# A change to a kernel

A Trainium2 kernel in raw Bass. Each change is traced through the code before it is run; then its result is given, and at the end why.

## The inputs

From the reference program:

~~~python
D_MODEL = 1024
BATCH = 1
SEQ = 256
DEPTH = 2
N_EVEN = (DEPTH + 1) // 2
N_ODD = DEPTH // 2
DN_ALPHA = (2.0 * DEPTH) ** 0.25
DN_BETA = (8.0 * DEPTH) ** -0.25
LN_EPS = 1e-5
NEG = -1e30
Q_BLOCK = 128
GM_WIDTH = D_MODEL // 2
GM_GROUPS = 4
GM_GROUP_DIM = GM_WIDTH // GM_GROUPS
GM_CHUNK = 128
MLA_HEADS = 8
MLA_NOPE = 64
MLA_ROPE = 32
MLA_V = 64
MLA_Q_RANK = D_MODEL // 4
MLA_KV_RANK = D_MODEL // 8
ROPE_BASE = 10000.0
AB_IN = 2 * GM_WIDTH + MLA_Q_RANK + MLA_KV_RANK + MLA_ROPE
AB_MIX = GM_WIDTH + MLA_HEADS * MLA_V
AB_SPLITS = (GM_WIDTH, 2 * GM_WIDTH, 2 * GM_WIDTH + MLA_Q_RANK,
             2 * GM_WIDTH + MLA_Q_RANK + MLA_KV_RANK)
NSA_HEADS = 16
NSA_GROUPS = 2
NSA_HPG = NSA_HEADS // NSA_GROUPS
NSA_DH = 64
NSA_CMP_LEN = 32
NSA_CMP_STRIDE = 16
NSA_CMP_HIDDEN = 256
NSA_SEL_LEN = 64
NSA_TOPK = 8
NSA_SEL_QBLOCK = 64
NSA_WINDOW = 512
NSA_BRANCHES = 3
NSA_KV = NSA_GROUPS * NSA_DH
C_MIX = NSA_HEADS * NSA_DH
NSA_FORCE = 1e4
MOE_GROUPS = 4
def setup_inputs(seed=0):
    out = dict(first_inputs(seed))
    for name, value in second_inputs(seed + 1).items():
        if name != "x":
            out[name + "_2"] = value
    return out
def setup_inputs(seed=0):
    import zlib
    import numpy as np
    out = dict(_drawn_inputs(seed))
    spreads = {}
    factors = {'ab_gm_ln_b': 7.038,
     'ab_mla_q_norm': 5.566,
     'ab_mla_kv_norm': 3.625,
     'c_cmp_pos': 3.972,
     'c_gate_b': 5.108,
     'moe_b_rg': 5.027,
     'moe_b_re': 5.488,
     'norm_mix_2': 7.652,
     'norm_ffn_2': 3.483,
     'attn_q_norm_2': 8.0,
     'attn_k_norm_2': 8.0,
     'moe_b_rg_2': 7.678,
     'moe_b_re_2': 6.547,
     'final_norm_2': 2.834}
    for name, (base, spread) in spreads.items():
        noise = np.random.default_rng([zlib.crc32(name.encode()), seed]).standard_normal(out[name].shape)
        drawn = base * np.exp(spread * noise) if base else spread * noise
        out[name] = __import__('jax').numpy.asarray(drawn.astype(out[name].dtype))
    for name, factor in factors.items():
        out[name] = (out[name] * factor).astype(out[name].dtype)
    return out
~~~

## The kernel

This version passes the check below. Parts that the changes do not touch are left out, as marked.

~~~python
from contextlib import ExitStack
import numpy as np
import concourse.bass as bass
from concourse import mybir
F32 = mybir.dt.float32
I32 = mybir.dt.int32
ALU = mybir.AluOpType
ACT = mybir.ActivationFunctionType
AX = mybir.AxisListType
P = 128
D = 1024
TOK = 256
TT = TOK // P
KC = D // P
# ... lines 15 to 35 left out
class Phase:
    def __init__(self, kind, layer, fn=0):
        self.kind, self.layer, self.fn = kind, layer, fn
        self.slot0 = 0
# ... lines 40 to 44 left out
    def slots(self):
        if self.kind == "moe":
            return ROUNDS * moe_slots(self.fn)
        return {"ab": 6, "nsa": 20, "mod": 0, "gqa": 18, "fourier": 2}[self.kind]
# ... lines 49 to 63 left out
ROWS_BY = {"gqa": 16, "fourier": 26}
def rows_before(moe, g):
    return sum(len(ns) for m in MOD_ROWS for h, ns in MOD_ROWS[m].items() if (m, h) < (moe, g))
class Place:
    def __init__(self, slot, use, after):
        self.slot, self.use, self.after = slot, use, after
def ring_places(plan):
    places = []
    last = {}
    uses = [0] * DEEP
    for ph in plan:
        if ph.kind == "moe":
            own = sorted(range(RING), key=lambda i: last.get(i, -1))
# ... lines 77 to 80 left out
        else:
            order = sorted(range(RING), key=lambda i: last.get(i, -1))
        rest = [i for i in order if i not in RETIRED.get(ph.moe, ())] if ph.kind == "moe" else order
        for n in range(ph.slots()):
            i = order[n] if n < len(order) else rest[(n - len(order)) % len(rest)]
            uses[i] += 1
            places.append(Place(i, uses[i], last.get(i)))
# ... lines 88 to 91 left out
def build_model(nc, a, out, plan):
    at = ring_places(plan)
    with ExitStack() as ctx:
# ... lines 95 to 100 left out
        XT = sb("XT", [P, KC, TOK])
# ... lines 102 to 107 left out
        early_rows = sb("early", [P, D])
# ... lines 109 to 118 left out
        before = sb("before", [P, P])
# ... lines 120 to 128 left out
        acc = ctx.enter_context(nc.psum_tensor("acc", [P, TT, D], F32))
# ... lines 130 to 134 left out
        full = [sem(f"slot{i}_full") for i in range(DEEP)]
# ... lines 136 to 156 left out
        S = {}
# ... lines 158 to 168 left out
        def slot(q):
            i = at[q].slot
            return ring[:, i, :] if i < RING else lent[i - RING]
        def slot_wait(eng, q):
            eng.wait_ge(full[at[q].slot], FILL * at[q].use)
# ... lines 174 to 176 left out
        def slot_fill(sp, q, parts):
            slot_free(sp, q)
            for dst, src in parts:
                sp.dma_start(dst, src).then_inc(full[at[q].slot], 16)
# ... lines 181 to 196 left out
        def source(ph):
            return X if ph.kind in ("ab", "nsa") or (ph.kind == "moe" and ph.fn == FN1) else HM
# ... lines 199 to 202 left out
        def input_wait(eng, ph, t=TT - 1):
# ... lines 204 to 217 left out
        def transpose_tensor(pe, src, ph):
            for t in range(TT):
                if ph.kind == "nsa":
# ... lines 221 to 276 left out
        def ln_vector(dve, ph, link, mixed=False):
# ... lines 278 to 366 left out
        m_xg = XT[:, :, 0:P]
# ... lines 368 to 373 left out
        m_yg = XT[:, :, P:TOK]
# ... lines 375 to 409 left out
        def router_tensor(pe, ph):
            src = source(ph)
            for t in range(TT):
# ... lines 413 to 421 left out
                for k in range(KC):
                    last = nc.tensor.matmul(pa[:, t, 0:NG + NE], XT[:, k, t * P:(t + 1) * P], wr[:, k, :], start=(k == 0), stop=(k == KC - 1))
# ... lines 424 to 503 left out
        def whole_sync(sp, ph, g):
            names = moe_names(ph)
            for i in range(moe_slots(ph.fn)):
                q = ph.slot0 + g * moe_slots(ph.fn) + i
                if at[q].after is None and at[q].slot >= RING:
                    lent_wait(sp, ph, at[q].slot)
                slot_free(sp, q)
                if across(ph.fn, g, i):
                    w, half, u = across(ph.fn, g, i)
                    src = names[w][g * SIDE:(g + 1) * SIDE].rearrange("j (h p u r) f -> h u p j (r f)", h=ph.fn // FN1, p=P, u=2)[half, u]
                    sp.dma_start(slot(q).rearrange("p (j f) -> p j f", j=SIDE), src).then_inc(full[at[q].slot], FILL)
# ... lines 515 to 517 left out
                sp.dma_start(slot(q).rearrange("p (j f) -> p j f", j=2), src).then_inc(full[at[q].slot], FILL)
        def lent_wait(sp, ph, i):
# ... lines 520 to 522 left out
            else:
                sp.wait_ge(s_out, mixer.out0 + mixer.nout)
                if mixer.kind == "nsa":
                    for n in (MODC - 2, MODC - 1):
                        sp.wait_ge(rows_moved[n % 2], rows_count(0, n))
        def round_sync(sp, ph, g, wait_free, fills, slot_of, inc):
            gate, up, down = moe_names(ph)
# ... lines 530 to 533 left out
            for i in range(n):
                dst = slot_of(i)
                wait_free(i)
                if i < n - n_down:
                    for m, w in enumerate((gate, up)):
# ... lines 539 to 547 left out
        def across_up_tensor(fn, rows, s0, bank, wait_full, free, slot_of, n, at_half=None):
# ... lines 549 to 626 left out
        def round_tensor(pe, ph, r, t, wait_full, free, slot_of, whole=False, g=None):
# ... lines 628 to 746 left out
        def moe_sync(sp, ph):
# ... lines 748 to 754 left out
            with sp.If(more > 0):
                sp.wait_ge(freed, ph.slot0 + PASS_AT * n)
# ... lines 757 to 766 left out
        def moe_tensor(pe, ph):
            n = moe_slots(ph.fn)
            router_tensor(pe, ph)
            def main_round(g):
                q = ph.slot0 + g * n
                round_tensor(pe, ph, R[0], g + ROUNDS * ph.moe, lambda i: slot_wait(pe, q + i), (freed, 1),
                             lambda i: slot(q + i), whole=True, g=g)
# ... lines 774 to 789 left out
        def moe_other(eng, ph, body):
            n = moe_slots(ph.fn)
            up = n - ph.fn // P
            def main_round(g):
                body(R[0], g + ROUNDS * ph.moe, g,
                     lambda e: e.wait_ge(freed, ph.slot0 + g * n + up - 2),
                     lambda e: e.wait_ge(freed, ph.slot0 + g * n + up),
                     lambda e: e.wait_ge(freed, ph.slot0 + g * n + n))
# ... lines 798 to 840 left out
        MODC = 6 * D // 512
# ... lines 842 to 848 left out
        part_copied, row_ps, row_copied = sem("part_copied"), sem("row_ps"), sem("row_copied")
        bias_loaded = sem("bias_loaded")
        rows_moved = [sem(f"rows_moved{i}") for i in range(2)]
        def rows_count(layer, n):
            done = 0
            for l in range(layer + 1):
                for m in range(n % 2, MODC if l < layer else n + 1, 2):
                    done += 32 if l == 0 and m < CTXC else 16
            return done
        def d_part(n, early):
            if early is None:
                return early_rows[:, n % 2 * 512:(n % 2 + 1) * 512]
            return work[:, 5120 + n % 2 * 512:5632 + n % 2 * 512] if n >= early else XT[:, 2 * (n % 2):2 * (n % 2) + 2, :].rearrange("p k c -> p (k c)")
        def w_mod_sync(sp, ph, layer):
            w = a["w_mod_2"][layer]
            for n in range(MODC):
                q = ph.slot_mod + n
                dst = slot(q).rearrange("p (k c) -> p k c", k=KC)
# ... lines 867 to 873 left out
        def between(block, ph, layer, early):
            def step(eng, i):
                n = early + i // 2
                if i % 2 and n < MODC:
                    block(eng, ph, layer, n, early)
            return step
        def block_tensor(pe, ph, layer, n, early):
            if n == 0:
                pe.wait_ge(cond_silu, layer + 1)
            else:
                pe.wait_ge(part_copied, MODC * layer + n)
            q = ph.slot_mod + n
            slot_wait(pe, q)
            w = slot(q).rearrange("p (k c) -> p k c", k=KC)
# ... lines 888 to 892 left out
        def block_scalar(act, ph, layer, n, early):
            act.wait_ge(freed, ph.slot_mod + n + 1)
            if n >= 2:
                act.wait_ge(rows_moved[n % 2], rows_count(layer, n - 2))
            nc.scalar.copy(d_part(n, early), d_bank).then_inc(part_copied, 1)
        def rows_pool(pool, layer, early):
            if layer:
                pool.wait_ge(row_ps, MODC + CTXC)
            pool.dma_start(mod_rows[64:64 + MODC, :], a["b_mod_2"][layer].rearrange("(n c) -> n c", c=512)).then_inc(bias_loaded, 16)
            for n in range(MODC):
                pool.wait_ge(part_copied, MODC * layer + n + 1)
                part = d_part(n, early)
# ... lines 905 to 907 left out
        flat_xt = XT[:, 0:4, :].rearrange("p k c -> p (k c)")
        def rows_tensor(pe, ph, g):
            blocks = MOD_ROWS.get(ph.moe, {}).get(g, ())
            if blocks:
                layer = int(ph.moe > 1)
                pe.wait_ge(bias_loaded, 16 * (layer + 1))
                for n in (MODC - 2, MODC - 1):
# ... lines 915 to 917 left out
        def rows_done(pe, ph, g):
            if g in MOD_ROWS.get(ph.moe, {}):
                pe.wait_ge(row_copied, rows_before(ph.moe, g) + 2)
        def rows_scalar(act, ph, g):
            blocks = MOD_ROWS.get(ph.moe, {}).get(g, ())
            if (ph.moe, g) == (1, 2):
                act.wait_ge(freed, ph.slot0 + 7)
            if (ph.moe, g) == (1, 6):
                act.wait_ge(cx_ready, 1)
            if (ph.moe, g) == (2, 1):
                act.wait_ge(freed, ph.slot0 + DEEP)
            for i, n in enumerate(blocks):
                act.wait_ge(row_ps, rows_before(ph.moe, g) + i + 1)
                dst = mod[:, n * 512:(n + 1) * 512] if n < MODC else c_mod[:, (n - MODC) * 512:(n - MODC + 1) * 512]
# ... lines 932 to 978 left out
        def stream_sync(sp, w, q0, n, kk, width):
            for i in range(n):
                dst = slot(q0 + i)[:, 0:kk * width].rearrange("p (k c) -> p k c", k=kk)
                src = weights_of(w, slice(0, width), kk, i)
                h = kk // 2
                slot_fill(sp, q0 + i, [(dst[:, 0:h, :], src[:, 0:h, :]), (dst[:, h:kk, :], src[:, h:kk, :])])
# ... lines 985 to 991 left out
        s_gated, s_out = sem("gated_inverse"), sem("heads_copied")
        def s_banks(i):
            return (pa, pb)[i % 2]
        CAUSAL = dict(e=t_e, more_blocks=None, width=lambda i: 6 * P, rows=[(0, 0, P), (P, 2, TOK)], blocks=[(0, 0), (P, P), (2 * P, 512), (3 * P, 512 + P), (512, TOK), (512 + P, 512 + TOK)])
        WHOLE = dict(e=t_e, more_blocks=None, width=lambda i: 8 * P, rows=[(0, 0, 512)], blocks=[(b * P, b * P) for b in range(8)])
        def pair_rows(v, lo, w):
            return v.rearrange("p (u c) -> p u c", u=2)[:, :, lo:lo + w]
        def att_tensor(pe, ph, sp):
            n0, n = ph.att0, ph.natt
            for i in range(n + 3):
                if i < n:
                    if i >= 2:
                        pe.wait_ge(s_exp, n0 + i - 1)
                    for dst, lhs, rhs, *first in sp["scores"](i, s_banks(i)):
                        last = nc.tensor.matmul(dst, lhs, rhs, start=first != [False], stop=True, skip_group_check=bool(first))
                    last.then_inc(s_done, 1)
                j = i - 2
                if 0 <= j < n:
                    pe.wait_ge(s_norm, n0 + j + 1)
                    if j >= 1:
                        pe.wait_ge(s_ptc, n0 + j)
                    for dst, src in sp["blocks"]:
                        last = nc.tensor.transpose(acc[:, 1, dst:dst + P], sp["e"][:, j % 2, src:src + P], ident[:, :])
                    if sp["more_blocks"]:
                        last = sp["more_blocks"](pe, j, last)
                    last.then_inc(s_pt, 1)
                j = i - 3
                if j >= 0:
                    pe.wait_ge(s_ptc, n0 + j + 1)
                    done = j // sp["per_pair"]
                    if j % sp["per_pair"] == 0 and done:
                        pe.wait_ge(s_out, ph.out0 + ph.nout - n // sp["per_pair"] + done)
                    for dst, lhs, rhs, first, end in sp["values"](j, sp["pt"][:, j % 2, :]):
                        last = nc.tensor.matmul(dst, lhs, rhs, start=first, stop=end, skip_group_check=True)
                    last.then_inc(s_pv, 1)
                if sp["extra"]:
                    sp["extra"](pe, i)
        def att_scalar(act, ph, sp):
            n0, n = ph.att0, ph.natt
            for i in range(n + 3):
# ... lines 1032 to 1050 left out
                if j >= 0 and j % sp["per_pair"] == sp["per_pair"] - 1:
                    act.wait_ge(s_pv, n0 + j + 1)
                    to, heads = sp["out"](j // sp["per_pair"])
                    nc.scalar.copy(to, heads).then_inc(s_out, 1)
                if sp["extra"]:
                    sp["extra"](act, i)
        def att_vector(dve, ph, sp):
            n0, n = ph.att0, ph.natt
            v = nc.vector
            for i in range(n + 1):
                if i < n:
                    dve.wait_ge(s_done, n0 + i + 1)
                    flat = s_banks(i)[:, :, :].rearrange("p a c -> p (a c)")
                    if sp["masked"]:
# ... lines 1065 to 1068 left out
                        dve.wait_ge(s_masked, ph.masked0 + i + 1)
                    if i >= 2:
                        dve.wait_ge(s_exp, n0 + i - 1)
                    for lo, k, width in sp["rows"]:
                        last = v.tensor_reduce(t_m[:, i % 2, k:k + 2], pair_rows(flat, lo, width), AX.X, ALU.max, negate=True)
                    last.then_inc(s_max, 1)
                j = i - 1
                if j >= 0:
                    dve.wait_ge(s_exp, n0 + j + 1)
                    sums = t_s[:, j % 2, 0:2 * len(sp["rows"])]
                    v.reciprocal(sums, sums).then_inc(s_sumr, 1)
                    dve.wait_ge(s_sumr, n0 + j + 1)
                    if sp["gate"]:
                        sums = sums.rearrange("p (t u) -> p t u", u=2)
                        v.tensor_tensor(sums, sums, sp["gate"](j), ALU.mult).then_inc(s_gated, 1)
                        dve.wait_ge(s_gated, j + 1)
                    for lo, k, width in sp["rows"]:
                        x = pair_rows(sp["e"][:, j % 2, :], lo, width)
                        last = v.tensor_tensor(x, x, bc(t_s[:, j % 2, k:k + 2].unsqueeze(2), [P, 2, width]), ALU.mult)
# ... lines 1088 to 1106 stand in the diff
                                            start=(c == 0), stop=(c == KC - 1))
                    if c == 3 and h == 1:
                        last.then_inc(freed, 1)
                if h == 0:
                    last.then_inc(mix_half, 1)
            last.then_inc(freed, 1)
            pe.wait_ge(freed, q0 + 2)
            pe.sem_inc(mix_done, 1)
        NH, HD, NKV = 16, 64, 4
        NKEY = 2 * TOK
        area = Area(work)
        g_k = area.take(4, NKV, 2, HD)
        g_v = area.take(4, NKV * HD)
        g_hct = area.take(KC, TOK)
        g_q = g_hct
        g_tmp = area.take(D)
        g_cx = area.take(TT, D)
        area.at = 8480
        g_root = area.take(48)
# ... lines 1126 to 1136 left out
        def gqa_spec(extra=None, extra_vector=None):
            def scores(i, banks):
# ... lines 1139 to 1142 left out
            def values(i, weights):
# ... lines 1144 to 1148 left out
            def out(n):
                t, pair = 2 * n // PAIRS, 2 * n % PAIRS
                return XT[:, pair:pair + 2, t * P:(t + 1) * P], acc[:, 0, 0:TOK].rearrange("p (n c) -> p n c", c=P)
            return dict(WHOLE, scores=scores, values=values, masked=False, gate=None, per_pair=2, extra=extra, extra_vector=extra_vector,
                        out=out, pt=work[:, 0:2048].rearrange("p (a c) -> p a c", a=2))
        BLOCK_AT = {i: n for n, i in enumerate([1, 2, 3, 4, *range(7, MODC + 3)])}
# ... lines 1155 to 1157 left out
        def gqa_sync(sp, ph):
            stream_sync(sp, a["attn_w_qkv_2"][0], ph.slot0, 4, 2, D + 2 * NKV * HD)
            w_mod_sync(sp, ph, 1)
            stream_sync(sp, a["attn_w_o_2"][0], ph.slot_mod + MODC, 2, 4, D)
# ... lines 1162 to 1169 left out
        def gqa_tensor(pe, ph):
            def w_of(k):
                return slot(ph.slot0 + k // 2)[:, 0:3072].rearrange("p (k c) -> p k c", k=2)[:, k % 2, :]
            pe.wait_ge(R[0]["y_copied"], 2 * ROUNDS * 2 + START)
            for k in range(KC):
                if k % 2 == 0:
                    slot_wait(pe, ph.slot0 + k // 2)
# ... lines 1177 to 1183 left out
            for k in range(KC):
                for t in range(TT):
                    last = nc.tensor.matmul(acc[:, 0, t * 512:(t + 1) * 512], XT[:, k, t * P:(t + 1) * P], w_of(k)[:, D:D + 512],
                                            start=(k == 0), stop=(k == KC - 1))
            last.then_inc(kv_done, 1)
            for k in range(KC):
                for h in range(2):
                    last = nc.tensor.matmul(acc[:, 1, h * 512:(h + 1) * 512], XT[:, k, 0:P], w_of(k)[:, h * 512:(h + 1) * 512],
# ... lines 1192 to 1199 left out
            for k in range(KC):
                for h in range(2):
                    last = nc.tensor.matmul(acc[:, 0, h * 512:(h + 1) * 512], XT[:, k, P:TOK], w_of(k)[:, h * 512:(h + 1) * 512],
# ... lines 1203 to 1205 left out
            pe.wait_ge(q_ready, 1)
            for c in range(KC):
                last = nc.tensor.transpose(acc[:, 1, c * P:(c + 1) * P], HM[:, 0, c * P:(c + 1) * P], ident[:, :])
            last.then_inc(qt_ps, 1)
            pe.wait_ge(kt_copied, 2)
            pe.wait_ge(qt_copied, 2)
            pe.wait_ge(q_copied, TT)
            def extra(pe, i):
                if i in BLOCK_AT:
                    if i == 7:
                        pe.wait_ge(qt_copied, 4)
                    block_tensor(pe, ph, 1, BLOCK_AT[i], None)
                if i in TURN_AT:
                    h = TURN_AT[i]
                    if h == 0:
                        pe.wait_ge(part_copied, MODC + 4)
                        pe.wait_ge(q_ready, 2)
                    else:
                        pe.wait_ge(qt_copied, 3)
# ... lines 1225 to 1232 stand in the diff
                act.wait_ge(h_ready, TT * moe.lnh + t + 1)
                square_scalar(act, X[:, t, :], 32 + t, spare_bank, tile_squares)
            act.wait_ge(kv_done, 1)
            for t in range(TT):
                nc.scalar.copy(g_k[:, 2 + t, :, 0, :], pa[:, t, 0:256].rearrange("p (j e) -> p j e", j=NKV)).then_inc(cx_kv, 1)
                nc.scalar.copy(g_v[:, 2 + t, :], pa[:, t, 256:512]).then_inc(cx_kv, 1)
            transpose_scalar(act, ph.xt, XT)
            cond_scalar(act, ph, 1)
            act.wait_ge(q_done, 1)
            nc.scalar.activation(g_sq[0], acc[:, 1, :], ACT.Square).then_inc(q_squared, 1)
            nc.scalar.copy(HM[:, 0, :], acc[:, 1, :]).then_inc(q_copied, 1)
            act.wait_ge(kt_ps, 1)
            nc.scalar.copy(g_kt[:, 0:2, :], pa[:, :, :]).then_inc(kt_copied, 1)
            nc.scalar.copy(g_kt[:, 2:4, :], pb[:, :, :]).then_inc(kt_copied, 1)
            act.wait_ge(freed, ph.slot0 + 4)
            nc.scalar.activation(g_sq[1], acc[:, 0, :], ACT.Square).then_inc(q_squared, 1)
            nc.scalar.copy(HM[:, 1, :], acc[:, 0, :]).then_inc(q_copied, 1)
            act.wait_ge(qt_ps, 1)
            nc.scalar.mul(g_q[:, 0:4, 0:P], acc[:, 1, 0:512].rearrange("p (k c) -> p k c", c=P), HD ** -0.5).then_inc(qt_copied, 1)
            def extra(act, i):
                if i in BLOCK_AT:
                    block_scalar(act, ph, 1, BLOCK_AT[i], None)
                if i in TURN_AT:
                    turned, to = second_heads(TURN_AT[i])
                    act.wait_ge(qt_ps, 2 + TURN_AT[i])
                    nc.scalar.mul(to, turned, HD ** -0.5).then_inc(qt_copied, 1)
            att_scalar(act, ph, gqa_spec(extra))
        def gqa_vector(dve, ph, link):
# ... lines 1261 to 1264 left out
            transpose_vector(dve, ph.xt, XT)
# ... lines 1266 to 1321 left out
            def extra(dve, i):
                if i == 0:
                    rstd_wait(dve)
                    dve.wait_ge(q_copied, TT)
                    link(scale(1))
                elif i <= 3:
                    rotate(heads(1), 1, 0, (i - 1,))
                    if i == 3:
                        dve.sem_inc(q_ready, 1)
            att_vector(dve, ph, gqa_spec(extra_vector=extra))
# ... lines 1332 to 1347 left out
        def fourier_sync(sp, ph):
            stream_sync(sp, a["fourier_w_o_2"][0], ph.slot0, 2, 4, D)
        def ahead_pool(pool, ph):
            if plan[ph.i + 1].layer == 0:
                pool.wait_ge(freed, ph.slot0 + 6)
                pool.dma_start(g_cx, a["ctx_2"][0].rearrange("(t p) d -> p t d", p=P)).then_inc(cx_loaded, 16)
            else:
                pool.wait_ge(cx_ready, 1)
                for n in (MODC - 2, MODC - 1):
# ... lines 1357 to 1369 left out
            next_router_pool(pool, ph)
            tile_pows(pool, RMS_EPS)
        def fourier_tensor(pe, ph):
            pe.wait_ge(f_loaded, 32)
            for t in range(TT):
                pe.wait_ge(h_half, TT * (ph.h - 1) + t + 1)
                for c in range(KC):
                    if c == KC // 2:
                        input_wait(pe, ph, t)
                    to = (pa, pb)[c // 4][:, c // 2 % 2, c % 2 * TOK:(c % 2 + 1) * TOK]
                    last = nc.tensor.matmul(to, HM[:, t, c * P:(c + 1) * P], f_tab[:, t, 0:TOK],
                                            start=(t == 0 and c % 2 == 0), stop=(t == 1), skip_group_check=True)
                    if t == 1 and c % 2:
                        last.then_inc(f_ps, 1)
            for g in range(KC // 2):
                pe.wait_ge(f_copied, g + 1)
                for c in range(2 * g, 2 * g + 2):
                    for s, n, at_ in ((0, EVEN, 0), (1, ODD, EVEN)):
                        for i in range(2):
# ... lines 1389 to 1395 stand in the diff
                nc.scalar.copy(f_a[:, 2 * g:2 * g + 2, :], (pa, pb)[g // 2][:, g % 2, :].rearrange("p (c n) -> p c n", c=2)).then_inc(f_copied, 1)
        def fourier_vector(dve, ph, link):
            v = nc.vector
            for t in range(TT):
                modulate_vector(dve, link, 0, t, TT * (ph.h - 1) + t + 1, plan[ph.i - 2])
            for g in range(KC // 2):
                dve.wait_ge(f_done, g + 1)
                both = acc[:, g // 2, g % 2 * 512:(g % 2 + 1) * 512].rearrange("p (c n) -> p c n", c=2)
                even, odd = both[:, :, 1:P], both[:, :, EVEN:TOK]
                to = XT[:, 2 * g:2 * g + 2, :]
                v.tensor_copy(to[:, :, 0:EVEN:P], both[:, :, 0:EVEN:P])
                v.tensor_copy(f_odd[:, g], odd).then_inc(f_turned, 1)
                dve.wait_ge(f_turned, g + 1)
                for c in range(2):
                    v.tensor_tensor(to[:, c, 1:P], even[:, c], f_odd[:, g, c], ALU.subtract)
                    last = v.tensor_tensor(to[:, c, TOK - 1:P:-1], even[:, c], f_odd[:, g, c], ALU.add)
                last.then_inc(s_out, 1)
            mixed_vector(dve, ph, link)
        NM, NOPE, ROPE, MV = 8, 64, 32, 64
        HQ = NOPE + ROPE
        GW = D // 2
        NGM = GW // P
# ... lines 1418 to 1423 left out
        b_u = wide.take(NGM, TOK)
# ... lines 1425 to 1430 left out
        b_bs = area.take(NGM, P)
        area.at = 8720
        b_wst = area.take(NGM, P)
# ... lines 1434 to 1445 left out
        b_wuk = hm.take(NM * NOPE)
        b_wuv = hm.take(NM * MV)
        b_posi = hm.take(TT).bitcast(I32)
        area = Area(work)
        area.at = 6144
        b_rot = area.take(2, 512)
        b_ws = area.take(NGM, P)
        b_mask = area.take(P)
        B_EARLY, B_SMALL = 5, 6
        b_early, b_small = sem("mla_tables_loaded"), sem("mla_small_loaded")
        mla_done = sem("mla_tensor_done")
        MLA = {n: i + 1 for i, n in enumerate("lat_done ws_ps v_done latt_ps u_half uq_done uk_done gm_ps b_qkt up_done b_kt_ps".split())}
        gelu_v, k_read, q_turned, vals_copied = sem("gelu_v_ready"), sem("keys_read"), sem("mla_queries_turned"), sem("values_copied")
        pad_cleared = sem("padding_cleared")
        ws_ready = sem("mixing_ready")
        ang_ready, trig_ready, gelu_ready = sem("angles_ready"), sem("trig_ready"), sem("gelu_ready")
        vn_ready, gm_read = sem("gmlp_normed"), sem("gmlp_read")
        lat_ready, latt_copied = sem("latents_ready"), sem("latents_t_copied")
        up_copied = sem("up_copied")
# ... lines 1465 to 1471 stand in the diff
                        yield banks[:, u, 2 * t * P:(2 * t + 1) * P], ident[:, :], causal[:, :], t == 0
                for t in range(TT):
                    for u in range(2):
                        w = (t + 1) * P
                        yield banks[:, u, t * P:t * P + w], b_qt[:, 2 * i + u, t * P:(t + 1) * P], b_kt[:, 2 * i + u, 0:w], False
            def values(i, weights):
                for t in range(TT):
                    for u in range(2):
# ... lines 1480 to 1486 stand in the diff
            sp.wait_ge(b_small, 16 * B_SMALL)
            stream_sync(sp, a["ab_w_o"][0], ph.slot0 + 4, 2, 4, D)
        def ab_pool(pool, ph):
            pool.wait_ge(consts, CONSTS)
            nc.gpsimd.memset(b_qt[HQ:P, :, :], 0.0).then_inc(pad_cleared, 1)
            pool.wait_ge(pad_cleared, 1)
            nc.gpsimd.memset(b_kt[HQ:P, :, :], 0.0).then_inc(pad_cleared, 1)
            pool.wait_ge(pad_cleared, 2)
            pow_pool(pool, slice(2, 6))
            pow_pool(pool, slice(0, 2))
            pool.wait_ge(vn_ready, 1)
            gain_pool(pool, ph.ln, a["ln1_g"][0], a["ln1_b"][0])
            next_router_pool(pool, ph)
            tile_pows(pool, None)
        def ab_tensor(pe, ph):
            transpose_tensor(pe, X, ph)
            pe.wait_ge(xt_ready, 4 * (ph.xt + 1))
            def w_of(k):
                return slot(ph.slot0 + k // 2)[:, 0:2 * AB_IN].rearrange("p (k c) -> p k c", k=2)[:, k % 2, :]
            def mixing_in(h):
                for k in range(KC):
                    for m in (2 * h, 2 * h + 1):
                        last = nc.tensor.matmul(pa[:, h, (m % 2) * TOK:(m % 2 + 1) * TOK], w_of(k)[:, m * P:(m + 1) * P], XT[:, k, :],
# ... lines 1510 to 1513 left out
            for k in range(KC):
                if k % 2 == 0:
                    slot_wait(pe, ph.slot0 + k // 2)
                for t in range(TT):
                    last = nc.tensor.matmul(acc[:, t, 512:512 + LAT], XT[:, k, t * P:(t + 1) * P], w_of(k)[:, 2 * GW:AB_IN],
# ... lines 1519 to 1521 left out
            for g in range(NGM):
# ... lines 1523 to 1525 left out
            for k in range(KC):
                for t in range(TT):
                    last = nc.tensor.matmul(acc[:, t, 0:GW], XT[:, k, t * P:(t + 1) * P], w_of(k)[:, GW:2 * GW],
# ... lines 1529 to 1552 left out
            for g in range(NGM):
                for n in range(TT):
                    last = nc.tensor.matmul(pb[:, g // 2, (g % 2) * TOK + n * P:(g % 2) * TOK + (n + 1) * P],
                                            b_v[:, n, g * P:(g + 1) * P], b_wst[:, g, :], start=True, stop=True)
            last.then_inc(mla_done, 1)
            pe.wait_ge(q_turned, 1)
            for h in range(NM):
                for t in range(TT):
                    at = (h % 4) * TOK + t * P
                    last = nc.tensor.transpose(acc[0:HQ, h // 4, at:at + P], b_q[:, t, h, :], ident[:, :])
            last.then_inc(mla_done, 1)
            pe.wait_ge(gelu_ready, 1)
            for t in range(TT):
                last = nc.tensor.matmul(pa[:, t, :], b_latt[:, 2, t * P:(t + 1) * P], b_wuv, start=True, stop=True)
            last.then_inc(mla_done, 1)
            for bank, free in ((pb, gm_read), (pa, vals_copied)):
                pe.wait_ge(free, 1)
                for h in range(4):
                    for t in range(TT):
                        at = (h % 2) * TOK + t * P
                        last = nc.tensor.transpose(bank[0:HQ, h // 2, at:at + P], b_k[:, t, (h if bank is pa else 4 + h), :], ident[:, :])
# ... lines 1574 to 1581 stand in the diff
                    (b_ws, a["ab_gm_ws"][0].rearrange("g t s -> t g s")),
                    (b_qg, a["ab_mla_q_norm"][0].partition_broadcast(P)), (b_kvg, a["ab_mla_kv_norm"][0].partition_broadcast(P))):
                act.dma_start(dst, src).then_inc(b_early, 16)
            slot_wait(act, ph.slot0 + 3)
            for dst, src in (
                    (b_wuq, a["ab_mla_w_uq"][0].rearrange("(c p) n -> p c n", p=P)),
                    (b_wuk, a["ab_mla_w_uk"][0]), (b_wuv, a["ab_mla_w_uv"][0]),
                    (b_bs, a["ab_gm_bs"][0].partition_broadcast(P)),
                    (gain[:, 0:GW], a["ab_gm_ln_g"][0].partition_broadcast(P)), (gain[:, GW:D], a["ab_gm_ln_b"][0].partition_broadcast(P))):
                act.dma_start(dst, src).then_inc(b_small, 16)
            act.wait_ge(ang_ready, 1)
            nc.scalar.activation(b_sin, b_ang[:, 0, :, :], ACT.Sin)
            nc.scalar.activation(b_cos, b_ang[:, 1, :, :], ACT.Sin).then_inc(trig_ready, 1)
            act.wait_ge(mla_done, MLA["v_done"])
            for t in range(TT):
                last = nc.scalar.activation(b_v[:, t, :], acc[:, t, 0:GW], ACT.Gelu_apprx_tanh)
            last.then_inc(gelu_v, 1)
            act.wait_ge(mla_done, MLA["latt_ps"])
            nc.scalar.copy(b_latt, pb[:, :, :].rearrange("p a (m c) -> p (a m) c", m=2)[:, 0:3, :]).then_inc(latt_copied, 1)
# ... lines 1601 to 1607 left out
            act.wait_ge(freed, ph.slot0 + 4)
# ... lines 1609 to 1617 left out
            att_scalar(act, ph, ab_spec())
        def ab_vector(dve, ph, link):
            v = nc.vector
            for n in range(4):
                dve.wait_ge(xt_ps, 4 * ph.xt + n + 1)
                v.tensor_copy(*turned_half(XT, n // 2, n % 2)).then_inc(xt_ready, 1)
# ... lines 1624 to 1639 left out
            link(v.tensor_tensor(b_wst, pb[:, 1, :].rearrange("p (g t) -> p g t", g=NGM), bc(b_mask.unsqueeze(1), [P, NGM, P]), ALU.mult))
# ... lines 1641 to 1700 left out
            y = XT[:, 0:NGM, :]
            link(v.tensor_tensor(y.rearrange("p g (n t) -> p g n t", n=TT), pb[:, :, :].rearrange("p a (m n t) -> p (a m) n t", m=2, n=TT),
                                 bc(b_bs.unsqueeze(2), [P, NGM, TT, P]), ALU.add))
# ... lines 1704 to 1706 left out
            dve.sem_inc(s_out, 1)
            dve.wait_ge(mla_done, MLA["b_kt_ps"])
            v.tensor_copy(b_kt[0:HQ, 4:8, :], pb[0:HQ, :, :].rearrange("p a (h c) -> p (a h) c", h=2)).then_inc(b_qktc, 1)
            att_vector(dve, ph, ab_spec())
            ln_vector(dve, ph, link, mixed=True)
        SH, SG, SD = 16, 2, 64
# ... lines 1713 to 1749 left out
        def nsa_spec(extra=None, extra_vector=None):
            def scores(i, banks):
# ... lines 1752 to 1766 left out
            def values(i, weights):
# ... lines 1768 to 1779 left out
            return dict(CAUSAL, scores=scores, values=values, more_blocks=more_blocks, width=lambda i: (6 + i % 2 * 2) * P, masked=True,
                        per_pair=2, extra=extra, extra_vector=extra_vector, out=lambda n: (XT[:, n, :], acc[:, 0, 0:TOK]),
                        pt=work[:, 9200:11248].rearrange("p (a c) -> p a c", a=2),
                        gate=lambda i: n_gate[:, :, (i % 2 + 1) * SH + i // 2 * 2:(i % 2 + 1) * SH + i // 2 * 2 + 2])
        def nsa_sync(sp, ph):
            for i, w in enumerate((a["c_w_ck1"][0], a["c_w_cv1"][0])):
                stream_sync(sp, w, ph.slot0 + i, 1, CC, HID)
            stream_sync(sp, a["c_w_in"][0], ph.slot0 + 2, 4, 2, C_IN)
            w_mod_sync(sp, ph, 0)
            stream_sync(sp, a["c_w_o"][0], ph.slot_mod + MODC, 2, 4, D)
# ... lines 1790 to 1811 left out
        def nsa_tensor(pe, ph):
            transpose_tensor(pe, X, ph)
            pe.wait_ge(xt_ready, 4 * (ph.xt + 1))
            def w_of(k):
                return slot(ph.slot0 + 2 + k // 2)[:, 0:2 * C_IN].rearrange("p (k c) -> p k c", k=2)[:, k % 2, :]
            for k in range(KC):
                if k % 2 == 0:
                    slot_wait(pe, ph.slot0 + 2 + k // 2)
                w = w_of(k)
                end = dict(stop=(k == KC - 1), skip_group_check=True)
                for a_, c0 in ((1, SQ), (0, SQ + 2 * P)):
                    for i in range(2):
                        at_ = c0 + i * P * (2 - a_)
                        nc.tensor.matmul(pa[:, a_, i * TOK:(i + 1) * TOK], w[:, at_:at_ + P], XT[:, k, :], start=(k == 0 and i == 0), **end)
                for t in range(TT):
                    lat = XT[:, k, t * P:(t + 1) * P]
# ... lines 1828 to 1830 left out
            def queries(ms, end=False):
                for k in range(KC):
                    for m in ms:
                        last = nc.tensor.matmul(acc[:, m // 4, (m % 4) * TOK:(m % 4 + 1) * TOK], w_of(k)[:, m * P:(m + 1) * P], XT[:, k, :],
# ... lines 1835 to 1849 left out
            for i in range(2):
                slot_wait(pe, ph.slot0 + i)
            for c in range(CC):
                for i in range(2):
                    w = slot(ph.slot0 + i).rearrange("p (c n) -> p c n", c=CC)
# ... lines 1855 to 1864 left out
            pe.wait_ge(small, ph.small)
            for u in range(2):
                for c in range(2):
                    nc.tensor.matmul(pb[u * SD:(u + 1) * SD, 1, 0:SG * NB], n_w2[:, 0, c, :], n_hidt[:, c, 0:SG * NB], start=(c == 0), stop=(c == 1))
            for u in range(2):
                for g in range(SG):
                    for c in range(2):
                        last = nc.tensor.matmul(pb[u * CAP:u * CAP + NB, 1, (g + 1) * SD:(g + 2) * SD], n_hidt[:, c, CAP + g * NB:CAP + (g + 1) * NB],
                                                n_w2[:, 1, c, :], start=(c == 0), stop=(c == 1))
            last.then_inc(n_cps, 1)
            queries((5,)).then_inc(n_qps, 1)
            pe.wait_ge(n_ccp, 2)
            pe.wait_ge(n_kcp, 1)
            pe.wait_ge(n_qcp, 2)
            block_scores(0)
            queries((6, 7), end=True)
            pe.wait_ge(n_qcp, 4)
            block_scores(1)
            pe.wait_ge(n_seen, 2)
# ... lines 1884 to 1891 stand in the diff
            for g in range(SG):
                for u in range(2):
                    last = nc.scalar.copy(n_kt[u * SD:(u + 1) * SD, :, g, :], pa[g * SD:(g + 1) * SD, 0, :].rearrange("p (i c) -> p i c", i=2))
            last.then_inc(n_kcp, 1)
            act.wait_ge(n_gin, 1)
            nc.scalar.activation(n_gate, n_gate, ACT.Sigmoid).then_inc(n_gout, 1)
            def scaled(b):
                if b < 3:
                    act.wait_ge(n_qps, b + 1)
                else:
                    act.wait_ge(freed, ph.slot0 + 6)
                nc.scalar.mul(n_qt[:, 2 * b:2 * b + 2, :], acc[:, b // 2, b % 2 * 512:(b % 2 + 1) * 512].rearrange("p (k c) -> p k c", c=TOK),
                              SD ** -0.5).then_inc(n_qcp, 1)
            def block_exp(g):
                act.wait_ge(n_xin, g + 1)
                e = n_e[:, :, g * GH:(g + 1) * GH, :].rearrange("p t h n -> p t (h n)")
                nc.scalar.activation(e, e, ACT.Exp).then_inc(n_xout, 1)
            scaled(0)
            act.wait_ge(freed, ph.slot0 + 2)
# ... lines 1911 to 1917 left out
            def extra(act, i):
                if i == 1:
                    block_exp(1)
                if 1 <= i <= MODC:
                    block_scalar(act, ph, 0, i - 1, 0)
            att_scalar(act, ph, nsa_spec(extra))
        def nsa_vector(dve, ph, link):
            v = nc.vector
            transpose_vector(dve, ph.xt, XT)
# ... lines 1927 to 1981 left out
            def extra(dve, i):
                if i == 0:
                    block_max(1)
                if i == 3:
                    block_sum(1)
                if i == 4:
                    block_weights(1)
            att_vector(dve, ph, nsa_spec(extra_vector=extra))
# ... lines 1990 to 1992 left out
        final = last_ph.kind not in ("ab", "nsa") and last_ph.fn != FN1
        @block.sync
        def _(sp):
# ... lines 1996 to 1998 left out
            for ph in plan:
                if ph.kind != "mod":
                    dict(ab=ab_sync, nsa=nsa_sync, gqa=gqa_sync, fourier=fourier_sync, moe=moe_sync)[ph.kind](sp, ph)
# ... lines 2002 to 2009 left out
        def _(pool):
            tables_pool(pool, Link(pool, poo))
            for ph in plan:
# ... lines 2013 to 2024 left out
                elif ph.kind != "mod":
                    dict(ab=ab_pool, nsa=nsa_pool, gqa=gqa_pool, fourier=fourier_pool)[ph.kind](pool, ph)
# ... lines 2027 to 2030 left out
        def _(pe):
            pe.sem_inc(xfreed, CREDIT)
            for r in R:
                for s in r.values():
                    pe.sem_inc(s, START)
            for ph in plan:
                if ph.kind == "moe":
                    moe_tensor(pe, ph)
                elif ph.kind != "mod":
                    dict(ab=ab_tensor, nsa=nsa_tensor, gqa=gqa_tensor, fourier=fourier_tensor)[ph.kind](pe, ph)
        @block.scalar
        def _(act):
            for ph in plan:
                if ph.kind == "moe":
# ... lines 2045 to 2048 left out
                    transpose_scalar(act, ph.xt, XT, 4)
# ... lines 2050 to 2052 left out
                    moe_other(act, ph, lambda r, t, g, gate, up, every: round_scalar(act, ph, r, t, g, gate, every))
                    if ph.fn == FN2:
                        summed_squares_scalar(act, ph)
                elif ph.kind != "mod":
                    dict(ab=ab_scalar, nsa=nsa_scalar, gqa=gqa_scalar, fourier=fourier_scalar)[ph.kind](act, ph)
        @block.vector
        def _(dve):
# ... lines 2060 to 2062 left out
            for ph in plan:
                if ph.kind == "moe":
                    router_vector(dve, ph, link)
                    moe_other(dve, ph, lambda r, t, g, gate, up, every: round_vector(dve, ph, link, r, t, g, up, every))
                    if ph.fn == FN1:
                        ln_vector(dve, ph, link)
                elif ph.kind != "mod":
                    dict(ab=ab_vector, nsa=nsa_vector, gqa=gqa_vector, fourier=fourier_vector)[ph.kind](dve, ph, link)
# ... lines 2071 to 2080 left out
def make_plan(kinds):
    plan = []
    slot = 0
    moe = xt = h = ln = small = att = out_ = masked = mix = x = 0
    for i, (kind, layer, fn) in enumerate(kinds):
        ph = Phase(kind, layer, fn)
        ph.i = i
        block1 = kind in ("ab", "nsa") or fn == FN1
        if not block1 and kind != "mod":
            h += 1
        ph.narrow = sum(q.fn == FN1 for q in plan)
        ph.slot0, ph.moe, ph.xt, ph.h, ph.ln, ph.att0, ph.out0, ph.masked0 = slot, moe, xt, h, ln, att, out_, masked
        ph.natt = {"ab": 4, "nsa": 16, "gqa": 16}.get(kind, 0)
        ph.slot_mod = slot + {"nsa": 6, "gqa": 4}.get(kind, 0)
        ph.nout = {"ab": 5, "nsa": 8, "gqa": 8, "fourier": 4}.get(kind, 0)
        small += 16 * {"ab": 0, "nsa": 9, "moe": 0, "gqa": 0, "fourier": 0, "mod": 0}[kind]
        ph.small = small
        slot += ph.slots()
        moe += kind == "moe"
        xt += {"mod": 0, "fourier": 0, "gqa": 1}.get(kind, 1)
        att += ph.natt
        out_ += ph.nout
        masked += ph.natt if kind == "nsa" else 0
        ln += kind not in ("mod", "gqa")
        ph.lnh = h
        h += block1
        ph.mix = mix
        mix += kind in ("ab", "nsa", "gqa", "fourier")
        if block1:
            x = TT
        ph.x0 = x
        x += TT if kind in ("gqa", "fourier") else 0
# ... lines 2113 to 2135 left out
KINDS = [("ab", 0, 0), ("moe", 0, FN1), ("nsa", 1, 0), ("moe", 1, FN1),
         ("mod", 0, 0), ("gqa", 0, 0), ("moe", 0, FN2), ("mod", 1, 0), ("fourier", 1, 0), ("moe", 1, FN2)]
# ... lines 2138 to 2160 left out
~~~

## The check

Each version is built for the chip and then run in the instruction-level simulator with its race detector on. The run must end, and the outputs must be finite and agree with the reference within bounds. A version can fail by a data race, a semaphore race, a deadlock, NaN or inf, wrong values, a read of memory that it has not written, or a refusal by the build. The simulator fills memory that was never written with NaN and refuses most reads of bytes that still belong to an earlier tile. The race detector takes semaphore waits and drains, with what follows from them, as order. Queue order serves between TensorE's matmuls and transposes, except in the row-tile case below; on another engine it does not order a compute instruction's write after an earlier compute instruction's read, whatever the distance. It also counts as data races, when nothing orders them, two engines on one PSUM bank and 32-partition quadrant, reads included; two matmuls from different row tiles of one tiling mode into one bank and quadrant; and two Pool instructions in which different Q7 cores both read or both write the same 16 partitions, the cores being counted from each operand's start partition. A wait on an engine's compute instruction covers its earlier compute instructions. Most reads of SBUF or PSUM bytes last written under another tensor's name are refused, padding included.

## Change 1, to the kernel above

~~~diff
--- before.py
+++ after.py
@@ -1088,19 +1088,32 @@
                     last.then_inc(s_norm, 1)
                 if sp["extra_vector"]:
                     sp["extra_vector"](dve, i)
-        def out_tensor(pe, ph, q0, grouped=False):
+        def heads_ready(ph, t, c):
+            if ph.kind == "ab":
+                return ph.out0 + max(1, c - 2)
+            if ph.kind == "nsa":
+                return ph.out0 + c + 1
+            return ph.out0 + (ph.nout // 2 * t + c // 2 + 1 if ph.kind == "gqa" else max(2, c // 2 + 1))
+        def out_row(q0, c):
+            return slot(q0 + c // 4).rearrange("p (k c) -> p k c", k=4)[:, c % 4, :]
+        def early_out_tensor(pe, ph, q0, chunks):
+            for c in chunks:
+                pe.wait_ge(s_out, heads_ready(ph, 0, c))
+                slot_wait(pe, q0 + c // 4)
+                nc.tensor.matmul(acc[:, 0, 512:D], XT[:, c, 0:P], out_row(q0, c)[:, 512:D], start=(c == 0), stop=(c == KC - 1))
+        def out_tensor(pe, ph, q0, early=0):
             def row(c):
-                return slot(q0 + c // 4).rearrange("p (k c) -> p k c", k=4)[:, c % 4, :]
-            pe.wait_ge(s_out, ph.out0 + (2 if grouped else ph.nout))
+                return out_row(q0, c)
             for c in range(KC):
-                if grouped and c in (4, 6):
-                    pe.wait_ge(s_out, ph.out0 + c // 2 + 1)
+                pe.wait_ge(s_out, heads_ready(ph, 0, c))
                 if c % 4 == 0:
                     slot_wait(pe, q0 + c // 4)
                 for h in range(2):
-                    last = nc.tensor.matmul(acc[:, 0, h * 512:(h + 1) * 512], XT[:, c, 0:P], row(c)[:, h * 512:(h + 1) * 512],
-                                            start=(c == 0), stop=(c == KC - 1))
+                    if h == 0 or c >= early:
+                        last = nc.tensor.matmul(acc[:, 0, h * 512:(h + 1) * 512], XT[:, c, 0:P], row(c)[:, h * 512:(h + 1) * 512],
+                                                start=(c == 0), stop=(c == KC - 1))
             last.then_inc(mix_done, 1)
+            pe.wait_ge(s_out, ph.out0 + ph.nout)
             for h in range(2):
                 for c in range(KC):
                     last = nc.tensor.matmul(acc[:, 1, h * 512:(h + 1) * 512], XT[:, c, P:TOK], row(c)[:, h * 512:(h + 1) * 512],
@@ -1225,8 +1238,12 @@
                     for c in range(4):
                         last = nc.tensor.transpose(second_heads(h)[0][:, c, :], HM[:, 1, (4 * h + c) * P:(4 * h + c + 1) * P], ident[:, :])
                     last.then_inc(qt_ps, 1)
+                if i in OUT_AT:
+                    pe.wait_ge(part_copied, 2 * MODC)
+                    early_out_tensor(pe, ph, ph.slot_mod + MODC, OUT_AT[i])
+            OUT_AT = {16: (0, 1), 17: (2,)}
             att_tensor(pe, ph, gqa_spec(extra))
-            out_tensor(pe, ph, ph.slot_mod + MODC)
+            out_tensor(pe, ph, ph.slot_mod + MODC, early=3)
         def gqa_scalar(act, ph):
             moe = plan[ph.i - 2]
             for t in range(TT):
@@ -1389,7 +1406,7 @@
                             last = nc.tensor.matmul(acc[:, c // 4, (c % 4) * TOK + at_:(c % 4) * TOK + at_ + n], waves(i, s, c % 2),
                                                     f_a[:, 2 * g + i, at_:at_ + n], start=(c % 2 == 0 and s == 0 and i == 0), stop=(i == 1), skip_group_check=True)
                 last.then_inc(f_done, 1)
-            out_tensor(pe, ph, ph.slot0, grouped=True)
+            out_tensor(pe, ph, ph.slot0)
         def fourier_scalar(act, ph):
             for g in range(KC // 2):
                 act.wait_ge(f_ps, g + 1)
@@ -1465,7 +1482,7 @@
         b_qktc = sem("mla_qkt_copied")
         TWO_PI = (6.28125, 1.93500518798828125e-3, 3.0198368e-7)
         MAGIC = 1.5 * 2.0 ** 23
-        def ab_spec():
+        def ab_spec(extra=None):
             def scores(i, banks):
                 for t in range(TT):
                     for u in range(2):
@@ -1480,7 +1497,7 @@
                         w = TOK - t * P
                         yield (acc[u * MV:(u + 1) * MV, 0, t * P:TOK], b_vals[:, t, (2 * i + u) * MV:(2 * i + u + 1) * MV],
                                weights[:, t * 512 + u * w:t * 512 + (u + 1) * w], t == 0, t == 1)
-            return dict(CAUSAL, scores=scores, values=values, masked=False, gate=None, per_pair=1, extra=None, extra_vector=None, out=lambda n: (XT[:, NGM + n, :], acc[:, 0, 0:TOK]),
+            return dict(CAUSAL, scores=scores, values=values, masked=False, gate=None, per_pair=1, extra=extra, extra_vector=None, out=lambda n: (XT[:, NGM + n, :], acc[:, 0, 0:TOK]),
                         pt=work[:, 4096:6144].rearrange("p (a c) -> p a c", a=2))
         def ab_sync(sp, ph):
             stream_sync(sp, a["ab_w_in"][0], ph.slot0, 4, 2, AB_IN)
@@ -1574,8 +1591,11 @@
                 last.then_inc(mla_done, 1)
             pe.wait_ge(b_qktc, 3)
             pe.wait_ge(pad_cleared, 2)
-            att_tensor(pe, ph, ab_spec())
-            out_tensor(pe, ph, ph.slot0 + 4)
+            OUT_AT = {1: (0,), 2: (1,), 3: (2,), 4: (3, 4), 5: (5,)}
+            def extra(pe, i):
+                early_out_tensor(pe, ph, ph.slot0 + 4, OUT_AT.get(i, ()))
+            att_tensor(pe, ph, ab_spec(extra))
+            out_tensor(pe, ph, ph.slot0 + 4, early=6)
         def ab_scalar(act, ph):
             for dst, src in (
                     (b_posi, a["pos_cols"]), (b_freq, a["freqs"][0].partition_broadcast(P)),
@@ -1884,8 +1904,12 @@
             def extra(pe, i):
                 if 1 <= i <= MODC:
                     block_tensor(pe, ph, 0, i - 1, 0)
+                if i == MODC + 1:
+                    pe.wait_ge(part_copied, MODC)
+                early_out_tensor(pe, ph, ph.slot_mod + MODC, OUT_AT.get(i, ()))
+            OUT_AT = {MODC + 1: (0,), MODC + 2: (1,), MODC + 3: (2, 3), MODC + 4: (4,), MODC + 5: (5, 6)}
             att_tensor(pe, ph, nsa_spec(extra))
-            out_tensor(pe, ph, ph.slot_mod + MODC)
+            out_tensor(pe, ph, ph.slot_mod + MODC, early=7)
         def nsa_scalar(act, ph):
             transpose_scalar(act, ph.xt, XT)
             act.wait_ge(n_first, 1)
~~~

### Trace

1. Hunks in order.
 - New `heads_ready(ph, t, c)` and `out_row`: semaphore targets on `s_out` and ring slices.
 - New `early_out_tensor`: TensorE writes `acc[:, 0, 512:D]`, reads `XT[:, c, 0:P]` and a ring slot.
 - `out_tensor`: the one wait for `ph.out0 + ph.nout` in front becomes a wait per chunk. Matmuls with h == 1 and c < early are skipped. The full wait moves behind the t = 0 half.
 - gqa: `OUT_AT = {16: (0, 1), 17: (2,)}`, a wait on `part_copied`, early=3.
 - fourier: `grouped=True` dropped.
 - ab: `ab_spec` takes `extra`, `OUT_AT` for trips 1 to 5, early=6.
 - nsa: `OUT_AT` from MODC + 1 to MODC + 5, a wait on `part_copied`, early=7.

2. Bank map. `acc` is [P, 2, 1024] F32, 8 KiB per partition. `acc[:, 0, 0:512]` is its bank 0, `acc[:, 0, 512:D]` bank 1, and `acc[:, 1, :]` banks 2 and 3. The attention loop transposes into `acc[:, 1, ...]` (2 and 3). Its outputs are read by ScalarE from `acc[:, 0, 0:TOK]`, in bank 0. The early matmuls take bank 1.

3. Do the early chunks cover each c exactly once? ab: 0, 1, 2, 3, 4, 5 early, then h == 1 for 6 and 7. nsa: 0 to 6 early, then 7. gqa: 0, 1, 2 early, then 3 to 7. `start=(c == 0)` falls on the first and `stop` on c = 7. The sum is complete.

4. Can an early wait hang in ab? n = 4, per_pair = 1, trips 0 to 6. `heads_ready` gives out0+1 for c = 0..3, then out0+2, +3, +4, +5. The first increment is `dve.sem_inc(s_out, 1)`, before the VectorE copy that increments `b_qktc`, for which TensorE waits (3) before attention. Head pair 0 gets its values at i = 3, so c = 4 at i = 4 waits on a copy whose `s_pv` is already issued. c = 5 at i = 5 needs pair 1, from i = 4. No cycle. That VectorE copy also lies behind the write of `XT[:, 0:NGM, :]`, so chunks 0 to 3 are covered.

5. nsa: n = 16, per_pair = 2, MODC = 12. Pair m is finished at i = 2m + 4. c = 0 at 13, 1 at 14, 2 and 3 at 15, 4 at 16, 5 and 6 at 17. c = 6 needs pair 6, finished at i = 16. That closes. gqa: c = 0, 1 need out0+1 and c = 2 needs out0+2, finished at i = 4 and 6; early use is at 16 and 17. No hang.

6. Is bank 1 free of `d_bank` work? The definition of `d_bank` is left out. In nsa the last block is at i = 12 and `pe.wait_ge(part_copied, MODC)` at 13 precedes the first early matmul. In gqa `BLOCK_AT` ends at i = 14 and `part_copied` must reach 2 * MODC at 16. `block_scalar` copies and then increments, so the copy out is complete either way. The output-weight slots come behind the modulation slots in the ring, whose blocks have all been issued by then. In ab the four input slots are freed before attention, shown by `act.wait_ge(freed, ph.slot0 + 4)`. `slot_wait` orders the load.

7. fourier: the old waits were 2 at c = 0, 3 at c = 4, 4 at c = 6. `max(2, c // 2 + 1)` gives 2, 2, 2, 2, 3, 3, 4, 4. The same order, and nout = 4 is already met at the added wait. XT halves: `to` for group g covers chunks 2g and 2g+1, so the counts suit. Here `acc` is itself the source of VectorE's reads: group 0 and 1 read `acc[:, 0]`, both complete at out0+2. Bank 0 and bank 1 are then free, and the `acc[:, 1]` half waits for out0+4.

8. The same question for attention phases: what did the removed front wait protect besides XT? In ab, the trip i = 6 (j = 3) runs `pe.wait_ge(s_ptc, n0 + 4)`, then `pe.wait_ge(s_out, ph.out0 + 5 - 4 + 3)` = out0+4, then writes the values into `acc[..., 0, t * P:TOK]` in bank 0 and increments `s_pv`. ScalarE then waits for `s_pv` and runs `nc.scalar.copy(to, heads).then_inc(s_out, 1)`, reading `acc[:, 0, 0:TOK]`, which makes out0+5.

9. TensorE goes on: `extra(pe, 6)` has no chunks. `out_tensor(..., early=6)` at c = 0 waits for `heads_ready(ph, 0, 0)` = out0+1, already met, and for a slot already waited for. With h == 0 it issues the matmul on `acc[:, 0, 0:512]`, start=True: bank 0, all four quadrants, columns 0 to 511. That covers exactly the 256 columns ScalarE still has to read for pair 3.

10. Is there another order between that copy and this matmul? Waits at c = 1 to 6 go up to out0+4 and come later anyway. The first wait for out0+5 stands at c = 7, behind seven writes to bank 0. The `s_ptc` wait at i = 6 precedes the values matmuls and cannot cover a read of their result. Thus nothing orders them. The PSUM page of the Trainium skill says a TensorE write and a ScalarE read on one bank and quadrant need a semaphore; the check counts it as a data race.

11. nsa likewise: at i = 18, j = 15 finishes pair 7, copied with out0+8. The last `s_out` wait in attention is at j = 14, out0+7. `out_tensor` c = 0 asks for out0+1 and writes bank 0; out0+8 is first asked at c = 7. In gqa the t = 0 half never asks for more than out0+4, so all eight bank 0 chunks can run against the copy of pair 7.

12. Weighing. The chunk counts, XT readiness, bank 1 ownership and ring order hold. The fault is the write-after-read on `acc[:, 0, 0:TOK]` at the start of `out_tensor`, met first in the ab phase. It needs no special schedule, since no path exists between the copy and the matmul. Clobbered heads could give wrong values as well, but the race detector should report first. The forecast is a data race on PSUM bank 0 between TensorE and ScalarE.

Verdict before the run: it fails with a data race (chance of passing: 4 in 100).

### Result

The version failed with a data race.

~~~text
PsumBankConflict: PSUM bank conflict (core 0): Activation READ(acc) and the earlier PE WRITE(acc) both use PSUM bank 0, partitions 0-31, and nothing orders them: the earlier instruction is PE instruction #227 and engine Activation is only synchronized with PE instructions through #220.
Prior Instruction I-1907 :  PE Matmult wait:S[heads_copied]>=4 out=[dt.float32@acc_set:[[2048, 128], [1, 512]]] in=[dt.float32@ring_set+22528:[[24576, 128], [1, 512]], dt.float32@XT_set+1536:[[2048, 128], [1, 128]]] start_tensor_calc=False stop_tensor_calc=False tile_size=(128, 128) tile_position=(0, 0) 
Current Instruction I-9042 : ACT TensorCopy wait:S[values_done]>=4 out=[dt.float32@XT_set+1792:[[2048, 128], [1, 256]]] in=[dt.float32@acc_set:[[2048, 128], [1, 256]]]  update:S[heads_copied]++1
~~~

## Trying a fix

Steps 9 and 10 found this. PE #227 is ab's c = 6, h = 0 matmul (XT offset 1536, wait 4); Activation's read for pair 3, written at 1792, is unordered with it. A full wait before bank 0 in early phases also mends nsa and gqa; fourier needs none.

~~~diff
--- before.py
+++ after.py
@@ -1105,4 +1105,6 @@
             def row(c):
                 return out_row(q0, c)
+            if early:
+                pe.wait_ge(s_out, ph.out0 + ph.nout)
             for c in range(KC):
                 pe.wait_ge(s_out, heads_ready(ph, 0, c))
~~~

In ab, nsa and gqa the last attention copy now precedes every bank 0 output matmul, while the early bank 1 chunks stay inside attention. ScalarE makes that copy after the already issued s_pv, so the wait cannot hang. Fourier passes early=0 and keeps its chunk waits. The remaining risk is a hidden conflict in nsa or gqa, where d_bank and other bank 1 users are left out; the part_copied waits likely cover them. Chance of passing: 85 in 100.

The patched version passed the check.

The pass confirms that the full wait closes the race in `ab`, and no fault showed in `nsa` or `gqa`, though neither was tested alone; the patched version was not run on a chip. It cures the fault and keeps the early matmuls. It gives up an overlap: bank 1 chunks left to `out_tensor` (6 in `ab`, 3 to 7 in `gqa`) also wait for the last copy. The forecast guessed at left-out `d_bank` lines.

## Why change 1 failed

The PSUM page of the Trainium skill decides it: two engines on one bank and quadrant need a semaphore order. Before the change, the front wait for `ph.out0 + ph.nout` gave it. On a chip the outcome depends on timing: an overlap gives `PSUM_COLLISION` and mostly wrong reads, and the c = 0 matmul with start=True can overwrite heads not yet copied.

The trace in hindsight. The forecast before the run was right, by the real cause. Steps 8 to 10 decided it, and they hold. The message prints c = 6, the last of the seven bank 0 writes that step 10 counts.

Step 6 rested on left-out lines for `d_bank` and the ring, and step 4 partly for the writes of `XT[:, 0:NGM, :]`; the later pass speaks for both in the simulator.

Step 11 named the same race in nsa and gqa, which the failing run did not reach. The patched version has it in neither, since its h == 0 matmuls come after the full count.

To carry over. When one wait for all copies is split into waits per input chunk, check what it also guarded: here the PSUM bank that the consumer's matmuls overwrite was still being read by the last of those copies.
